# A change to a kernel

A Trainium2 kernel in Tile. Each change is traced through the code before it is run; then its result is given, and at the end why.

## The inputs

From the reference program:

~~~python
D_MODEL = 1024
BATCH = 1
SEQ = 1024
DEPTH = 1
CHUNK = 64
SUB = 16
N_SUB = CHUNK // SUB
EPS = 1e-6
A_HEADS = 8
A_DK = 128
A_KEY = A_HEADS * A_DK
A_DV = D_MODEL // A_HEADS
B_HEADS = 4
B_KEY = D_MODEL // 2
B_DK = B_KEY // B_HEADS
B_DV = D_MODEL // B_HEADS
B_RANK = 16
B_GATE_NORM = 16.0
C_HEADS = 8
C_DK = 128
C_KEY = C_HEADS * C_DK
C_DV = D_MODEL // C_HEADS
C_CONV = 4
C_QKV = 2 * C_KEY + D_MODEL
D_FF = 4 * D_MODEL
N_BRANCH = 3
SPLITS = (A_KEY, A_KEY, D_MODEL, D_MODEL,
          B_KEY, B_KEY, D_MODEL, B_RANK, D_MODEL,
          C_QKV, C_HEADS, C_HEADS, D_MODEL,
          N_BRANCH * D_MODEL)
N_IN = 2 * A_KEY + 2 * D_MODEL + 2 * B_KEY + 2 * D_MODEL + B_RANK + C_QKV + 2 * C_HEADS + D_MODEL + N_BRANCH * D_MODEL
_first_inputs = first_inputs
_narrow_inputs = first_inputs
D_MIX = D_MODEL
HEAD_DIM = 64
A_WIDTH = 3 * D_MIX // 8
A_HEADS_2 = A_WIDTH // HEAD_DIM
A_BLOCK = 128
B_WIDTH = 3 * D_MIX // 8
B_HEADS_2 = B_WIDTH // HEAD_DIM
def setup_inputs(seed=0):
    out = dict(first_inputs(seed))
    for name, value in second_inputs(seed + 1).items():
        if name != "x":
            out[name + "_2"] = value
    return out
def setup_inputs(seed=0):
    import zlib
    import numpy as np
    out = dict(_drawn_inputs(seed))
    spreads = {}
    factors = {'norm_mix_g_2': 8.0,
     'a_v_norm_g_2': 8.0,
     'a_spatial_w_2': 2.679,
     'a_spatial_b_2': 8.0,
     'b_conv_b_2': 8.0,
     'b_rg_w_2': 8.0,
     'b_rg_b_2': 64.0,
     'b_ig_w_2': 7.202,
     'b_ig_b_2': 64.0,
     'b_lambda_2': 4.785,
     'c_a_re_2': 64.0,
     'c_a_im_2': 39.048,
     'c_log_dt_2': 6.667,
     'c_b_re_2': 58.112,
     'c_b_im_2': 59.992,
     'c_c_re_2': 57.696,
     'c_c_im_2': 60.248,
     'c_glu_w_2': 7.092,
     'c_glu_b_2': 8.0,
     'mix_out_norm_g_2': 8.0,
     'norm_ffn_g_2': 8.0,
     'router_group_w_2': 4.708,
     'router_group_b_2': 8.0,
     'router_expert_w_2': 5.799,
     'router_expert_b_2': 64.0,
     'expert_w_gate_2': 4.708,
     'expert_w_up_2': 4.353,
     'expert_w_down_2': 4.366,
     'final_norm_g_2': 8.364}
    for name, (base, spread) in spreads.items():
        noise = np.random.default_rng([zlib.crc32(name.encode()), seed]).standard_normal(out[name].shape)
        drawn = base * np.exp(spread * noise) if base else spread * noise
        out[name] = jnp.asarray(drawn.astype(out[name].dtype))
    for name, factor in factors.items():
        out[name] = (out[name] * factor).astype(out[name].dtype)
    return out
~~~

## The kernel

This version passes the check below. Parts that the changes do not touch are left out, as marked.

~~~python
import math
from contextlib import ExitStack
import concourse.bass as bass
import concourse.tile as tile
from concourse import mybir
from concourse._compat import with_exitstack
import concourse._compat as _compat
def _quiet(msg, *args, **kwargs):
    pass
_compat.warn_once_per_call_stack = _quiet
_compat.log.warn_once_per_call_stack = _quiet
F32 = mybir.dt.float32
F32R = mybir.dt.float32r
I32 = mybir.dt.int32
U32 = mybir.dt.uint32
AF = mybir.ActivationFunctionType
OP = mybir.AluOpType
AX = mybir.AxisListType
PSUM = bass.MemoryType.PSUM
DRAM = bass.MemoryType.DRAM
POOL = mybir.EngineType.Pool
PE = mybir.EngineType.PE
T = 1024
D = 1024
NT = 8
EPS = 1e-6
PASSES = ((0, 0), (0, 1), (1, 0))
def bcast_rows(ap, n, parts=128):
    return bass.AP(tensor=ap.tensor, offset=ap.offset, ap=[[0, parts], [1, n]])
class Kern:
# ... lines 31 to 37 stand in the diff
        s.clk = 0.0
        s.cst = ctx.enter_context(tc.tile_pool(name="cst", bufs=1))
        s.dr = ctx.enter_context(tc.tile_pool(name="dr", bufs=1, space=DRAM))
        s.pp = ctx.enter_context(tc.tile_pool(name="pp", bufs=1, space=PSUM))
        s.consts()
    def emit(s, name, ap, view=None):
        if name in s.dbg:
            d = s.dbg[name]
            s.nc.sync.dma_start(view(d) if view else d, ap)
    def pool(s, name, side=None):
        return s.tc.tile_pool(name=name, bufs=1, side=side, reuse_waits="tile")
    def mm(s, out, a, b, start=True, stop=True, **kw):
        n, m = math.prod(b.shape[1:]), math.prod(a.shape[1:])
        s.clk += (max(n, 2 * m) if b.dtype == F32R else 4 * max(n, m)) / 2400.0
        return s.nc.tensor.matmul(out, a, b, start=start, stop=stop, **kw)
    def tr(s, out, a, ident):
        s.clk += 0.107
        return s.nc.tensor.transpose(out, a, ident)
    def psd(s):
        return s.pp.tile([128, 512], F32, name="pd", tag="pd", bufs=4)
    def psl(s):
        return s.pp.tile([128, 512], F32, name="pl", tag="pl", bufs=2)
    def pss(s):
        return s.pp.tile([128, 512], F32, name="ps", tag="ps", bufs=1)
    def pst(s):
        return s.pp.tile([128, 512], F32, name="pt", tag="pt", bufs=1)
    def consts(s):
        nc, cst = s.nc, s.cst
        with s.pool("cw") as w:
            fi = w.tile([128, 128], I32, name="fi")
            nc.gpsimd.iota(fi, pattern=[[1, 128]], base=0, channel_multiplier=0)
            pi = w.tile([128, 128], I32, name="pi")
            nc.gpsimd.iota(pi, pattern=[[0, 128]], base=0, channel_multiplier=1)
            xo = w.tile([128, 128], I32, name="xo")
            nc.vector.tensor_tensor(xo, fi, pi, op=OP.bitwise_xor)
            xf = w.tile([128, 128], F32, name="xf")
            nc.vector.tensor_copy(xf, xo)
            df = w.tile([128, 128], I32, name="df")
            nc.gpsimd.iota(df, pattern=[[1, 128]], base=0, channel_multiplier=-1)
            dff = w.tile([128, 128], F32, name="dff")
            nc.vector.tensor_copy(dff, df)
            s.ident = cst.tile([128, 128], F32, name="ident")
            nc.vector.tensor_scalar(s.ident, dff, 0.0, None, op0=OP.is_equal)
            s.ge = cst.tile([128, 128], F32, name="ge")
            nc.vector.tensor_scalar(s.ge, dff, 0.0, None, op0=OP.is_ge)
            s.mneg = cst.tile([128, 128], F32, name="mneg")
            nc.vector.tensor_scalar(s.mneg, s.ge, 1.0, 1e30, op0=OP.subtract, op1=OP.mult)
            s.ones = cst.tile([128, 128], F32, name="ones")
            nc.vector.memset(s.ones, 1.0)
            s.gt = gt = cst.tile([128, 128], F32, name="gt")
            nc.vector.tensor_scalar(gt, dff, 0.0, None, op0=OP.is_gt)
            s.lev = {}
            for h in (1, 2, 4, 8, 16):
                a = w.tile([128, 128], F32, name="lva", bufs=2)
                nc.vector.scalar_tensor_tensor(a, xf, float(h), gt, op0=OP.is_ge, op1=OP.mult)
                m = cst.tile([128, 128], mybir.dt.uint8, name=f"lv{h}")
                nc.vector.scalar_tensor_tensor(m, xf, float(2 * h), a, op0=OP.is_lt, op1=OP.mult)
                s.lev[h] = m
        s.mhalf = cst.tile([128, 16], F32, name="mhalf")
        nc.vector.memset(s.mhalf, -0.5)
    def rsqrt(s, out, in_, scale, eps, n):
        nc = s.nc
        nc.vector.tensor_scalar(out, in_, scale, eps, op0=OP.mult, op1=OP.add)
        nc.gpsimd.tensor_tensor(out, out, s.mhalf[:, :n], op=OP.pow)
    def split(s, dst, src, n):
        s.nc.scalar.copy(dst[:, 0], src)
        s.nc.vector.tensor_sub(dst[:, 1], src, dst[:, 0].bitcast(F32))
    def piece(s, parts, k, at=None):
        raw = s.wp.tile([128, 512], F32, name="wr", tag="wr", bufs=2)
        off = 0
        for ap in parts:
            n = ap.shape[2]
            s.nc.sync.dma_start(raw.rearrange("p (k n) -> p k n", k=k)[:, :, off:off + n], ap)
            off += n
        if at is None:
            at = s.wp, "wh", 3
        if isinstance(at, tuple):
            wp, tag, bufs = at
            w = wp.tile([128, 2, 512], F32R, name="wh", tag=tag, bufs=bufs)
        else:
            w = at
# ... lines 119 to 124 left out
    def wcols(s, ap, *ranges, at=(None,) * 4):
        v = ap.rearrange("(k p) n -> p k n", p=128)
        return [s.piece([v[:, 2 * kp:2 * kp + 2, a:a + n] for a, n in ranges], 2, at[kp])
                for kp in range(4)]
# ... lines 129 to 131 left out
    def g_dense_ch(s, hT, W, evac, ths=(0, 1), ns=(0, 1)):
        acc = {}
        for kp in range(4):
            for n in ns:
                for th in ths:
                    if kp == 0:
                        acc[n, th] = s.psd()
                    ps = acc[n, th]
                    for k in range(2):
                        for i, (a, b) in enumerate(PASSES):
                            s.mm(ps, W[kp][:, a, k, n * 128:(n + 1) * 128], hT[th][:, b, 2 * kp + k, :],
                                 start=(kp == 0 and k == 0 and i == 0), stop=(kp == 3 and k == 1 and i == 2))
                        if k == 0:
                            yield
                    if kp == 3:
                        with s.tc.high_priority(s.PRI):
                            evac(n, th, ps)
                    yield
    def g_dense_tok(s, hT, W, evac, tps=range(4)):
# ... lines 151 to 172 left out
    def dense_ch(s, *a, **k):
        s.run(s.g_dense_ch(*a, **k))
# ... lines 175 to 219 left out
        for g in range(2):
            pt = s.psl()
            for k in range(4):
                nc.tensor.transpose(pt[:, k * 128:(k + 1) * 128],
                                    src[:, (4 * g + k) * 128:(4 * g + k + 1) * 128], s.ident)
            pv = pt.rearrange("p (k t) -> p k t", k=4)
            hi = dst[:, 0, 4 * g:4 * g + 4, t4 * 128:(t4 + 1) * 128]
            nc.scalar.copy(hi, pv)
            nc.vector.tensor_sub(dst[:, 1, 4 * g:4 * g + 4, t4 * 128:(t4 + 1) * 128], pv,
                                 hi.bitcast(F32))
    def phase0(s, hT):
        nc, A = s.nc, s.A
        g = s.wk.tile([128, D], F32, name="gain0", tag="Gc", bufs=1)
        nc.scalar.dma_start(g, bcast_rows(A["ln_mix_pre"], D))
        x = A["x"][0].rearrange("(t p) d -> t p d", p=128)
        def norm(t):
            xt = s.wc.tile([128, D], F32, name="xt", tag="wc", bufs=3)
            nc.sync.dma_start(xt, x[t])
            h = s.wc.tile([128, D], F32, name="h0", tag="ic", bufs=4)
            r = s.wk.tile([128, 1], F32, name="r0", tag="css", bufs=3)
            nc.scalar.activation(h, xt, AF.Square, accum_out=r)
            s.rsqrt(r, r, 1.0 / D, EPS, 1)
            nc.vector.scalar_tensor_tensor(h, xt, r, g, op0=OP.mult, op1=OP.mult)
            return h
        h = norm(0)
        for t in range(NT):
            nxt = norm(t + 1) if t < NT - 1 else None
            s.to_T(h, hT[t // 4], t % 4)
            h = nxt
            yield
    OFF = dict(a_q=0, a_f=1024, a_i=2048, a_g=3072, b_q=4096, b_k=4608, b_v=5120, b_gk=6144,
               b_g=6160, c_q=7184, c_k=8208, c_v=9232, c_a=10256, c_b=10264, c_g=10272,
               m=11296)
    def phase1(s):
        nc, tc, A = s.nc, s.tc, s.A
        O = s.OFF
        w_in = A["w_in"][0]
        yT_d = s.dr.tile([D, T], F32, name="yT_d")
        with ExitStack() as es:
            hp = es.enter_context(s.pool("hT1"))
            hT = [hp.tile([128, 2, 8, 512], F32R, name=f"hT{i}") for i in range(2)]
            s.wc = es.enter_context(s.pool("wc"))
            wk = es.enter_context(s.pool("wk"))
            s.wk = wk
            s.nb_d = s.dr.tile([32, 1024], F32, name="nb_d")
            s.yb_d = s.dr.tile([32, 1024], F32, name="yb_d")
            s.Y = s.wc.tile([128, 8, 128], F32, name="Y")
            nc.gpsimd.memset(s.Y, 0.0)
            s.x = s.phase0(hT)
            for t in range(4):
                next(s.x)
            s.params1()
            with tc.manual_schedule(engines={PE}):
                s.units(hT, w_in, yT_d)
        return yT_d
    def units(s, hT, w_in, yT_d):
        O = s.OFF
        free = s.free = dict(ic=4, ia=3, G=2, Gc=1, V=1)
        s.flag = flag = set()
        QC, QF, QA, QB = [], [], [], []
        s.yacc = {}
        on = s.on
        def ready(tag, n):
            return lambda: free[tag] >= n
        def flush(j):
            if {("A", 2 * j), ("A", 2 * j + 1), ("B", j), ("C", 2 * j), ("C", 2 * j + 1)} <= flag:
                QF.append(s.flush_y(j, yT_d))
        def gate(key, tag, off_g, off_m, onorm):
            def fn():
                free[tag] -= 1
                G = yield from s.gates(hT, w_in, off_g, off_m, onorm, tag, 2 if tag == "G" else 1)
                flag.add(key)
                s.Gs[key] = G
            return ready(tag, 1), fn
        s.Gs = {}
        P0 = dict(h=0, j=0, hh=0)
        V0 = s.wk.tile([128, 2, 2, 512], F32R, name="V0", tag="V", bufs=1)
        blocks = []
        def first():
            free["ic"] -= 2
            free["ia"] -= 3
            P = P0
            W1 = s.wcols(w_in, (O["c_q"], 128), (O["c_k"], 128),
                         at=(V0[:, 0], V0[:, 1], (s.wk, "wa", 2), (s.wk, "wa", 2)))
            W2 = s.wcols(w_in, (O["a_q"], 128), (O["a_f"], 128), at=(None, None, None, (s.wk, "G", 2)))
            outs, ev1 = s.conv_block((0, 8))
            qkf, ev2 = s.branch_a(0)
            n = 0
            for W, ev in ((W1, ev1), (W2, ev2)):
                for _ in s.g_dense_ch(hT, W, ev, ths=(0,)):
                    n += 1
                    if n % 8 == 6:
# ... lines 312 to 322 stand in the diff
                h = 2 * j + hh
                P = dict(h=h, j=j, hh=hh) if h else P0
                def cqk(P=P, h=h):
                    free["ic"] -= 2
                    W = s.wcols(w_in, (O["c_q"] + h * 128, 128), (O["c_k"] + h * 128, 128))
                    outs, ev = s.conv_block((h, 8 + h))
                    yield from s.g_dense_ch(hT, W, ev)
                    P["q"], P["k"] = outs
                    QC.append(s.chain_c(P, flush))
                def cv(P=P, h=h):
                    free["ic"] -= 1
                    W = s.wcols(w_in, (O["c_v"] + h * 128, 128))
                    outs, ev = s.conv_block((16 + h,))
                    yield from s.g_dense_ch(hT, W, ev, ns=(0,))
                    P["v"], = outs
                    flag.add(("cv", h))
                def aqf(h=h, j=j, hh=hh):
                    free["ia"] -= 3
                    W = s.wcols(w_in, (O["a_q"] + h * 128, 128), (O["a_f"] + h * 128, 128))
                    qkf, ev = s.branch_a(h)
                    yield from s.g_dense_ch(hT, W, ev)
                    QA.append(s.gla(qkf, ("A", h), j, hh * 128, 128, hh * 128, 0.5, True, flush))
                def v(j=j, off=O["a_i"], key="VA"):
                    free["V"] -= 1
                    s.V = yield from s.v_block(hT, w_in, off + j * 256)
                    flag.add((key, j))
                if h:
                    blocks.append((ready("ic", 2), cqk))
                blocks.append((ready("ic", 1), cv))
                if hh == 0:
                    blocks.append((ready("V", 1), v))
                if h:
                    blocks.append((ready("ia", 3), aqf))
                blocks += [gate(("GA", h), "G", O["a_g"] + h * 128, O["m"] + h * 128, on["hgrn_onorm"]),
                           gate(("GC", h), "Gc", O["c_g"] + h * 128, O["m"] + 2048 + h * 128,
                                on["gdn_onorm"])]
            def bqk(j=j):
                free["ia"] -= 3
                qkf = yield from s.branch_b(hT, w_in, j)
                QA.append(s.gla(qkf, ("B", j), j, 0, 256, 0, 128.0 ** -0.5, False, flush))
            blocks.append((lambda: free["ia"] >= 3 and "fB" in flag, bqk))
            for e in range(2):
                blocks.append(gate(("GB", j, e), "G", O["b_g"] + j * 256 + e * 128,
                                   O["m"] + 1024 + j * 256 + e * 128,
                                   on["gla_onorm"][:, e * 128:(e + 1) * 128]))
            blocks.append((ready("V", 1), lambda v=v, j=j: v(j, O["b_v"], "VB")))
        s.drive(blocks, [QC, QF, QA, QB])
        print("CLK", s.clk, "IDLE", s.idle)
    def params1(s):
        nc, A, cst = s.nc, s.A, s.cst
        wk = s.wk
        lg = wk.tile([128, 8], F32, name="lg")
        nc.scalar.dma_start(lg, A["hgrn_lb_logits"][0].rearrange("(h p) -> p h", p=128))
        e = wk.tile([128, 8], F32, name="lbe")
        nc.vector.tensor_sub(e, lg, lg)
        nc.scalar.activation(e, e, AF.Exp)
        r = wk.tile([128, 8], F32, name="lbr")
        nc.vector.reciprocal(r, e)
        nc.vector.tensor_mul(e, e, r)
        lb = wk.tile([128, 8], F32, name="lb")
        nc.vector.tensor_sub(lb, e, e)
        nc.vector.tensor_scalar(lb, lb, 0.0, 1.0, op0=OP.max, op1=OP.min)
        s.lb_half = cst.tile([128, 8], F32, name="lb_half")
        nc.vector.tensor_scalar(s.lb_half, lb, -0.5, 0.5, op0=OP.mult, op1=OP.add)
        s.lb_nhalf = cst.tile([128, 8], F32, name="lb_nhalf")
        nc.vector.tensor_scalar(s.lb_nhalf, lb, 0.5, -0.5, op0=OP.mult, op1=OP.add)
        s.lb_off = cst.tile([128, 8], F32, name="lb_off")
        nc.vector.tensor_add(s.lb_off, s.lb_half, lb)
        s.on = {}
        for n, w in (("hgrn_onorm", 128), ("gla_onorm", 256), ("gdn_onorm", 128)):
            t = cst.tile([128, w], F32, name=n)
            nc.scalar.dma_start(t, bcast_rows(A[n], w))
            s.on[n] = t
        s.gkb = cst.tile([128, 4], F32, name="gkb")
        nc.scalar.dma_start(s.gkb, A["gla_b_gk"][0].rearrange("(h p) -> p h", p=128))
        s.cw = cst.tile([128, 4, 24], F32, name="cw")
        for i in range(4):
            nc.scalar.dma_start(s.cw[:, i], A["gdn_conv"][0][i].rearrange("(c p) -> p c", p=128))
    def small1(s, hT, w_in, QB):
        nc, A, cst, wk = s.nc, s.A, s.cst, s.wk
        O = s.OFF
        raw = s.wc.tile([128, 8, 32], F32, name="wsr", tag="be", bufs=1)
        v = w_in.rearrange("(k p) n -> p k n", p=128)
        nc.scalar.dma_start(raw[:, :, 0:16], v[:, :, O["b_gk"]:O["b_gk"] + 16])
        nc.scalar.dma_start(raw[:, :, 16:32], v[:, :, O["c_a"]:O["c_a"] + 16])
        ws = s.wc.tile([128, 2, 256], F32R, name="wss", tag="br", bufs=1)
        s.split(ws, raw.rearrange("p k n -> p (k n)"), 256)
        s.free["G"] -= 1
        sm = s.wk.tile([32, T], F32, name="sm", tag="G", bufs=2)
        for th in range(2):
            ps = s.psl()
            for k in range(8):
                for i, (a, b) in enumerate(PASSES):
                    s.mm(ps[:32], ws[:, a, k * 32:(k + 1) * 32], hT[th][:, b, k, :],
                         start=(k == 0 and i == 0), stop=(k == 7 and i == 2))
            yield 0.0
            nc.vector.tensor_copy(sm[:, th * 512:(th + 1) * 512], ps[:32])
        s.sm = sm
        yield 2.0
        pt = s.pst()
        for c in range(8):
            s.tr(pt[:, c * 32:(c + 1) * 32], sm[:, c * 128:(c + 1) * 128],
                                s.ident[:32, :32])
        ab = wk.tile([128, 2, 8, 8], F32, name="cab")
        pv = pt[:, :256].rearrange("p (c n) -> p c n", c=8)
        for i in range(2):
            nc.vector.tensor_copy(ab[:, i].rearrange("p h c -> p c h"), pv[:, :, 16 + 8 * i:24 + 8 * i])
        dtb = wk.tile([128, 2, 8], F32, name="dtb")
        nc.scalar.dma_start(dtb[:, 0], bcast_rows(A["gdn_dt_bias"], 8))
        nc.scalar.dma_start(dtb[:, 1], bcast_rows(A["gdn_a_log"], 8))
        ea = wk.tile([128, 8], F32, name="ea")
        nc.scalar.activation(ea, dtb[:, 1], AF.Exp)
        xa = wk.tile([128, 8, 8], F32, name="xa")
        nc.vector.tensor_add(xa, ab[:, 0], dtb[:, 0, :, None].to_broadcast([128, 8, 8]))
        u = wk.tile([128, 8, 8], F32, name="xu")
        nc.scalar.activation(u, xa, AF.Abs)
        nc.scalar.activation(u, u, AF.Exp, scale=-1.0)
        nc.scalar.activation(u, u, AF.Ln, bias=1.0)
        nc.vector.scalar_tensor_tensor(u, xa, 0.0, u, op0=OP.max, op1=OP.add)
        la = xa.rearrange("p h c -> p (h c)")
        nc.vector.scalar_tensor_tensor(la.rearrange("p (h c) -> p h c", h=8), u, -1.0,
                                       ea[:, :, None].to_broadcast([128, 8, 8]),
                                       op0=OP.mult, op1=OP.mult)
        s.beta = cst.tile([128, 64], F32, name="beta")
        nc.scalar.activation(s.beta, ab[:, 1].rearrange("p h c -> p (h c)"), AF.Tanh, scale=0.5)
        nc.vector.tensor_scalar(s.beta, s.beta, 0.5, 0.5, op0=OP.mult, op1=OP.add)
        yield 6.0
        pb = s.pss()
        s.mm(pb[:, :64], s.ge, la)
        s.mm(pb[:, 64:128], s.ones, la)
        s.bcol = cst.tile([128, 64], F32, name="bcol")
        nc.vector.tensor_copy(s.bcol, pb[:, :64])
        s.alast = cst.tile([128, 64], F32, name="alast")
        nc.scalar.activation(s.alast, pb[:, 64:128], AF.Exp)
        s.kds = cst.tile([128, 64], F32, name="kds")
        nc.vector.tensor_sub(s.kds, pb[:, 64:128], s.bcol)
        nc.scalar.activation(s.kds, s.kds, AF.Exp)
        s.nbe = cst.tile([128, 64], F32, name="nbe")
        nc.scalar.activation(s.nbe, s.bcol, AF.Exp)
        nc.vector.scalar_tensor_tensor(s.nbe, s.nbe, -1.0, s.beta, op0=OP.mult, op1=OP.mult)
        s.hbeta = cst.tile([128, 64], F32, name="hbeta")
        nc.vector.tensor_scalar(s.hbeta, s.beta, 0.5, None, op0=OP.mult)
        s.rows = s.dr.tile([2, 64, 128], F32, name="rows")
        yield 2.0
        pr = s.pst()
        s.tr(pr[:64, 0:128], s.bcol, s.ident)
        s.tr(pr[:64, 128:256], s.beta, s.ident)
        rw = s.wc.tile([64, 256], F32, name="rw", tag="oc", bufs=1)
        nc.vector.tensor_copy(rw, pr[:64, :256])
        for i in range(2):
            nc.scalar.dma_start(s.rows[i], rw[:, i * 128:(i + 1) * 128])
        QB.append(s.decay_b())
        yield 4.0
    def decay_b(s):
        nc, A, wk = s.nc, s.A, s.wk
# ... lines 478 to 484 stand in the diff
            mn = []
            for th in range(2):
                ps = s.psl()
                s.mm(ps, gw[:, h * 128:(h + 1) * 128], s.sm[:16, th * 512:(th + 1) * 512])
                nc.scalar.activation(fs[th], ps, AF.Abs, bias=s.gkb[:, h:h + 1])
                mn.append(wk.tile([128, 512], F32, name="gmn", tag="tmp2", bufs=2))
                nc.vector.tensor_scalar(mn[th], ps, s.gkb[:, h:h + 1], 0.0, op0=OP.add, op1=OP.min)
            nc.scalar.activation(f, f, AF.Exp, scale=-1.0)
            nc.scalar.activation(f, f, AF.Ln, bias=1.0)
            for th in range(2):
                nc.gpsimd.tensor_sub(fs[th], mn[th], fs[th])
            nc.scalar.activation(f, f, AF.Exp, scale=1.0 / 16.0)
            yield s.W_FB
            nc.scalar.dma_start(s.fB[h], f)
        s.free["G"] += 1
        s.flag.add("fB")
    def gates(s, hT, w_in, off_g, off_m, onorm, tag="G", bufs=2):
        nc, wk = s.nc, s.wk
        G = wk.tile([128, 8, 128], F32, name="G", tag=tag, bufs=bufs)
        W = s.wcols(w_in, (off_g, 128), (off_m, 128))
        ob = onorm[:, None, :].to_broadcast([128, 2, 128])
        def ev(tp, ps):
            t = wk.tile([128, 2, 256], F32, name="tg", tag="te", bufs=s.B_TE)
            nc.scalar.activation(t, ps, AF.Tanh, scale=0.5)
            nc.gpsimd.tensor_scalar(t[:, :, 128:], t[:, :, 128:], 1.0, None, op0=OP.add)
            nc.gpsimd.tensor_mul(t[:, :, 128:], t[:, :, 128:], ob)
            nc.vector.scalar_tensor_tensor(t[:, :, :128], t[:, :, :128], 1.0, ps[:, :, :128],
                                           op0=OP.add, op1=OP.mult)
            nc.vector.tensor_mul(G[:, 2 * tp:2 * tp + 2], t[:, :, :128], t[:, :, 128:])
        yield from s.g_dense_tok(hT, W, ev)
        return G
    def finish(s, y, po, cs, dv, G, gc, rho, osc, first):
        nc, wk = s.nc, s.wk
        n = len(cs)
        sq = wk.tile([128, 512], F32, name="osq", tag="tmp2", bufs=2)
        nc.scalar.activation(sq[:, :n * dv], po, AF.Square)
        ss = wk.tile([128, 4], F32, name="oss", bufs=3)
        nc.vector.tensor_reduce(ss[:, :n], sq[:, :n * dv].rearrange("p (c d) -> p c d", c=n),
                                axis=AX.X, op=OP.add)
        r = wk.tile([128, 4], F32, name="orr", bufs=3)
        if rho is not None:
            nc.vector.tensor_mul(ss[:, :n], ss[:, :n], rho)
            nc.vector.tensor_mul(ss[:, :n], ss[:, :n], rho)
        s.rsqrt(r[:, :n], ss[:, :n], osc * osc / dv, EPS, n)
        if rho is not None:
            nc.vector.scalar_tensor_tensor(r[:, :n], r[:, :n], osc * 0.25, rho, op0=OP.mult, op1=OP.mult)
        else:
            nc.vector.tensor_scalar(r[:, :n], r[:, :n], osc * 0.25, None, op0=OP.mult)
        pv = po.rearrange("p (c d) -> p c d", c=n)
        tmp = None if first else wk.tile([128, 512], F32, name="oy", tag="tmp2", bufs=2)
        for i, c in enumerate(cs):
            dst = y[:, c, gc:gc + dv] if first else tmp[:, i * dv:(i + 1) * dv]
            for e in range(dv // 128):
                x = slice(e * 128, (e + 1) * 128)
                nc.vector.scalar_tensor_tensor(dst[:, x], pv[:, i, x], r[:, i:i + 1], G[e][:, c],
                                               op0=OP.mult, op1=OP.mult)
        if not first:
            yv = y[:, cs[0]:cs[0] + n, gc:gc + dv]
            nc.gpsimd.tensor_add(yv, yv, tmp[:, :n * dv].rearrange("p (c d) -> p c d", c=n))
    def gla(s, qkf, key, j, vc, dv, gc, osc, first, flush):
        nc, wk, flag, free = s.nc, s.wk, s.flag, s.free
        q, k, f = qkf
        AT = wk.tile([128, 8, 128], F32, name="AT", tag="wa", bufs=2)
        idb = s.ident[:, None, :].to_broadcast([128, 4, 128])
        yield 2.5
        for g in range(2):
            ps = s.psl()
            for c in range(4):
                x = slice((4 * g + c) * 128, (4 * g + c + 1) * 128)
                s.mm(ps[:, c * 128:(c + 1) * 128], k[:, x], q[:, x])
            nc.vector.tensor_mul(AT[:, 4 * g:4 * g + 4], ps.rearrange("p (c i) -> p c i", c=4), idb)
        nc.vector.tensor_mul(q, q, f)
        yield s.W_Q0
        tot = f
        h = 1
        while h <= 64:
            if h <= 16:
                ps = s.psl()
                m = 64 // h
                for c in range(8):
# ... lines 565 to 601 left out
        KT = wk.tile([128, 8, 128], F32, name="KT", tag="wa", bufs=2)
# ... lines 603 to 608 left out
        if key[0] == "A":
            need = {("VA", j), ("G" + key[0], key[1])}
# ... lines 611 to 614 left out
        G = [s.Gs[x] for x in sorted(need) if x[0] != "VA" and x[0] != "VB"]
# ... lines 616 to 620 left out
        for c in range(8):
# ... lines 622 to 638 left out
            if c % n == n - 1:
                s.finish(s.yacc[j], po, list(range(c - n + 1, c + 1)), dv, G, gc, None, osc, first)
# ... lines 641 to 644 left out
        free["G"] += len(G)
# ... lines 646 to 648 left out
        flush(j)
    def v_block(s, hT, w_in, off):
        nc, wk = s.nc, s.wk
        V = wk.tile([128, 8, 256], F32, name="V", tag="V", bufs=1)
        W = s.wcols(w_in, (off, 256))
        yield from s.g_dense_tok(hT, W, lambda tp, ps: nc.scalar.copy(V[:, 2 * tp:2 * tp + 2], ps))
        return V
    def branch_a(s, h):
        nc, wk = s.nc, s.wk
# ... lines 658 to 672 left out
    def branch_b(s, hT, w_in, j):
        nc, wk, O = s.nc, s.wk, s.OFF
        W = s.wcols(w_in, (O["b_q"] + j * 128, 128), (O["b_k"] + j * 128, 128))
# ... lines 676 to 681 left out
        yield from s.g_dense_ch(hT, W, ev)
        return q, k, f
    def flush_y(s, j, yT_d):
        nc, wk = s.nc, s.wk
        y = s.yacc[j]
        yield s.W_FL
# ... lines 688 to 699 left out
        nc, wk = s.nc, s.wk
# ... lines 701 to 711 left out
    def conv_block(s, cis):
        nc, wk = s.nc, s.wk
        outs = []
        R = {}
        def ev(n, th, ps):
# ... lines 717 to 719 left out
            if th == 1:
                outs.append(s.conv_silu(R[n], cis[n], n))
        return outs, ev
    def tok_ss(s, src, keep, ss):
        nc, wk = s.nc, s.wk
# ... lines 725 to 735 left out
    def prep_c(s, P):
        nc, wk = s.nc, s.wk
# ... lines 738 to 743 left out
        be = s.wc.tile([128, 8, 128], F32, name="be", tag="be", bufs=1)
# ... lines 745 to 751 left out
        yield s.W_PC
        Kt = s.wc.tile([128, 8, 128], F32, name="Kt", tag="wc", bufs=3)
        ss = wk.tile([128, 8], F32, name="css", bufs=3)
        yield from s.tok_ss(k, Kt, ss)
# ... lines 756 to 760 left out
        yield from s.tok_ss(q, None, ss)
# ... lines 762 to 788 left out
        nc, wk = s.nc, s.wk
# ... lines 790 to 800 left out
        nc, wk = s.nc, s.wk
# ... lines 802 to 805 left out
        pr = s.wc.tile([128, 8, 32], F32, name="prd", bufs=1)
# ... lines 807 to 818 left out
        nc, wk = s.nc, s.wk
# ... lines 820 to 872 left out
    def chain_c(s, P, flush):
        nc, wk, h, j, hh, flag = s.nc, s.wk, P["h"], P["j"], P["hh"], s.flag
        yield from s.prep_c(P)
        yield lambda: ("cv", h) in flag
        yield from s.prep_v(P)
# ... lines 878 to 891 left out
        for c in range(8):
# ... lines 893 to 901 left out
            else:
# ... lines 903 to 907 left out
                yield s.W_R
# ... lines 909 to 935 left out
        flush(j)
# ... lines 937 to 940 left out
    def residual(s, pool, row, x_src, x_dst, gpost, gnext, hT, t, hr=2):
# ... lines 942 to 955 left out
    def phase2(s, hp, yT_d, x1_d):
        nc, tc, A = s.nc, s.tc, s.A
        w = A["w_out"][0].rearrange("(k p) n -> p k n", p=128)
        yv = yT_d.rearrange("(k p) t -> p k t", p=128)
        hT = [None, None]
        with s.pool("pw") as pw, s.pool("p2") as pl:
            yT = [hp.tile([128, 2, 8, 512], F32R, name="yT", tag="hT", bufs=2) for _ in range(2)]
            W = []
            for k in range(8):
                for kw in {0: (0, 1, 2, 3), 4: (4, 5, 6, 7)}.get(k, ()):
                    W.append([s.piece([w[:, kw:kw + 1, nh * 512:(nh + 1) * 512]], 1,
# ... lines 967 to 989 left out
    def phase3(s, hp, hT, x1_d, x2_d):
        nc, tc, A = s.nc, s.tc, s.A
# ... lines 992 to 994 left out
        with s.pool("p3") as pl:
            acc = pl.tile([128, 8, D], F32, name="acc")
            ups = {}
            def expand(fb):
# ... lines 999 to 1008 left out
                s.dense_ch(hT, s.wcols(up, (fb * 256, 256)), ev)
# ... lines 1010 to 1024 left out
            def rows(fb, nh, at=None):
                return [s.piece([dv[:, 2 * fb + k:2 * fb + k + 1, nh * 512:(nh + 1) * 512]], 1, at)
# ... lines 1027 to 1059 left out
    def s5_tables(s, pl):
        nc, A, cst = s.nc, s.A, s.cst
# ... lines 1062 to 1074 left out
        are, aim, dt = k[:, 0], k[:, 1], k[:, 2]
# ... lines 1076 to 1141 left out
        W = pl.tile([128, 2, 8, 8, 16], F32, name="s5W", tag="s5W", bufs=1)
# ... lines 1143 to 1208 left out
    def phase4(s, hp, hT, x2_d, x3_d, hn_d, next_pools):
        nc, tc, A = s.nc, s.tc, s.A
        pl = s.p4
# ... lines 1212 to 1255 left out
        s.dense_ch(hT, s.wcols(w, (1536, 256)),
# ... lines 1257 to 1272 left out
        s.dense_ch(hT, s.wcols(w, (768, 256)), ev_b(0))
        hs = [s.rglru(pl, t4, bx[m], m, cw, cb, rgb, igb, m4, gw) for m in range(2)]
        s.dense_ch(hT, s.wcols(w, (1024, 256)), ev_b(2))
        hs.append(s.rglru(pl, t4, bx[2], 2, cw, cb, rgb, igb, m4, gw))
        s.dense_ch(hT, s.wcols(w, (1280, 256)), ev_b(4))
        for m in range(3):
            nc.vector.tensor_mul(hs[m], hs[m], bg[m])
            yB.append(hs[m])
# ... lines 1281 to 1306 left out
        s.dense_ch(hT, s.wcols(w, (384, 256)), ev_a(0))
        s.dense_ch(hT, s.wcols(w, (640, 128), (0, 128)), ev_a(2))
# ... lines 1309 to 1320 left out
        s.dense_ch(hT, s.wcols(w, (128, 256)), ev_a(4))
        yA = []
        for m in range(3):
# ... lines 1324 to 1336 left out
            yA.append(u)
# ... lines 1338 to 1366 left out
    def s5_front(s, pl, t4, e, cx):
# ... lines 1368 to 1409 left out
        for i in range(2):
# ... lines 1411 to 1418 left out
            S.append(ov)
        def back(dcol, glb):
# ... lines 1421 to 1446 left out
            for g in range(2):
# ... lines 1448 to 1456 left out
                yg.append(yc)
            out = []
            for n in range(2):
# ... lines 1460 to 1473 left out
                out.append(y)
            return out
        return back
    def project(s, hp, t4, e9, yA, yB, yC, x2_d, x3_d, hn_d, next_pools):
        nc, tc, A, pl = s.nc, s.tc, s.A, s.p4
# ... lines 1479 to 1482 left out
        wr = pl.tile([128, 8, 20], F32, name="wr")
# ... lines 1484 to 1522 left out
        def partial(ks, r):
            for cb in range(4):
                x = slice(cb * 256, (cb + 1) * 256)
                acc = [s.psd() for _ in range(4)]
                for kk in (ks[:2], ks[2:]):
                    if not kk:
                        continue
                    W = s.piece([w[:, kk[0]:kk[-1] + 1, x]], len(kk))
# ... lines 1531 to 1541 left out
        for t in range(8):
            o1.append(t4("o1"))
# ... lines 1544 to 1551 left out
                raw = s.wp.tile([128, 512], F32, name="wr", tag="wr", bufs=2)
# ... lines 1553 to 1627 left out
    def route(s, lg, lo, hi, tl):
# ... lines 1629 to 1642 left out
        G = lg[:, lo:hi, 0:4]
        first_max(G, gm, ohg)
        ge = tl("gex", n, 4)
        V.tensor_sub(ge, G, gm[:, :, None].to_broadcast([128, n, 4]))
# ... lines 1647 to 1727 left out
    def load(s, n, after=None):
        A, P = s.A, s.parts
        while len(P) < min(n, 100):
# ... lines 1731 to 1744 left out
            P.append(t)
# ... lines 1746 to 1751 left out
    def moe(s, hn_d, y_d):
        nc, tc, A = s.nc, s.tc, s.A
        V = nc.vector
        with s.pool("me") as pl:
# ... lines 1756 to 1850 left out
            with tc.manual_schedule(engines={POOL}):
                x = {e: [first(e)] for e in range(2)}
                for e in range(2):
                    x[e].append(second(e))
# ... lines 1855 to 1886 left out
    def combine(s, y_d):
        nc, tc, A = s.nc, s.tc, s.A
        V = nc.vector
        with s.pool("p7") as pl:
# ... lines 1891 to 1893 left out
            for t in range(8):
                x = s.parts[96 + t // 2][:, t % 2]
                ys = []
                for i in range(2):
                    y = pl.tile([128, D], F32, name=f"yg{i}", bufs=4)
                    nc.sync.dma_start(y, y_d[i * T + t * 128:i * T + t * 128 + 128])
                    ys.append(y)
# ... lines 1901 to 1916 left out
    def second(s, ds, yT_d, x1_d, x2_d, x3_d, hn_d, y_d):
        with ExitStack() as es:
# ... lines 1919 to 1924 left out
            def next_pools():
                ds.close()
                s.rw.append(es.enter_context(s.pool("rwa")))
# ... lines 1928 to 1930 left out
            s.rw.append(es.enter_context(s.pool("rwb")))
# ... lines 1932 to 1937 left out
_INS = [
    "x", "ln_mix_pre", "ln_mix_post", "ln_mlp_pre", "ln_mlp_post", "w_in", "hgrn_lb_logits", "gla_w_gk",
# ... lines 1940 to 1947 left out
def kernel(**inputs):
    import numpy as _np
    import concourse.bacc as _bacc
    from concourse.bass_utils import run_bass_kernel_spmd as _run
# ... lines 1952 to 1964 left out
~~~

## The check

Each version is built for the chip and then run in the instruction-level simulator with its race detector on. The run must end, and the outputs must be finite and agree with the reference within bounds. A version can fail by a data race, a semaphore race, a deadlock, NaN or inf, wrong values, a read of memory that it has not written, or a refusal by the build. The simulator fills memory that was never written with NaN and refuses most reads of bytes that still belong to an earlier tile. Tile gives a tile its slot at its first write; tiles of one tag take their slots in the order in which the code first writes them, while other ready work may be reordered; a deadlock over slots is found when the kernel is built. The race detector takes semaphore waits and drains, with what follows from them, as order. Queue order serves between TensorE's matmuls and transposes, except in the row-tile case below; on another engine it does not order a compute instruction's write after an earlier compute instruction's read, whatever the distance. It also counts as data races, when nothing orders them, two engines on one PSUM bank and 32-partition quadrant, reads included; two matmuls from different row tiles of one tiling mode into one bank and quadrant; and two Pool instructions in which different Q7 cores both read or both write the same 16 partitions, the cores being counted from each operand's start partition. A wait on an engine's compute instruction covers its earlier compute instructions. Most reads of SBUF or PSUM bytes last written under another tensor's name are refused, padding included.

## Change 1, to the kernel above

~~~diff
--- before.py
+++ after.py
@@ -31,7 +31,7 @@
     PRI, PRC = 4000, 8000
     AHEAD = 6
     W_Q0, W_LV, W_S, W_FI, W_T, W_H, W_BI = 3.0, 2.2, 1.0, 4.5, 1.3, 1.0, 40.0
-    W_FL, W_PC, W_R, W_FB = 12.0, 14.0, 1.0, 8.0
+    W_FL, W_PC, W_R, W_FB, W_F0 = 12.0, 14.0, 1.0, 16.0, 10.0
     B_RAW, B_TE, LATE, B_RW, ROUTE, EARLY = 2, 2, 2, (10, 4), 6, 6
     def __init__(s, ctx, tc, A, out, dbg):
         s.ctx, s.tc, s.nc, s.A, s.out, s.dbg = ctx, tc, tc.nc, A, out, dbg or {}
@@ -312,11 +312,11 @@
                         next(s.x)
                     yield
             QC.append(s.small1(hT, w_in, QB))
+            yield from s.g_dense_ch(hT, W2, ev2, ths=(1,))
+            QA.append(s.gla(qkf, ("A", 0), 0, 0, 128, 0, 0.5, True, flush))
             yield from s.g_dense_ch(hT, W1, ev1, ths=(1,))
             P["q"], P["k"] = outs
             QC.append(s.chain_c(P, flush))
-            yield from s.g_dense_ch(hT, W2, ev2, ths=(1,))
-            QA.append(s.gla(qkf, ("A", 0), 0, 0, 128, 0, 0.5, True, flush))
         blocks.append((None, first))
         for j in range(4):
             for hh in range(2):
@@ -478,7 +478,7 @@
         gw = s.wc.tile([16, 512], F32, name="gw", tag="oc", bufs=1)
         nc.scalar.dma_start(gw, A["gla_w_gk"][0])
         s.fB = s.dr.tile([4, 128, T], F32, name="fB")
-        yield 3.0
+        yield s.W_F0
         for h in range(4):
             f = s.wc.tile([128, T], F32, name="fb", tag="raw", bufs=s.B_RAW)
             fs = [f[:, th * 512:(th + 1) * 512] for th in range(2)]
~~~

### Trace

1. Hunks in order:
   - Constants: `W_FB` becomes 16.0 and a new `W_F0 = 10.0` is added. Only generator delays change.
   - `first()`: the `ths=(1,)` half of W2 and the `QA.append(s.gla(qkf, ("A", 0), ...))` now precede the `ths=(1,)` half of W1 and its `chain_c`. Tags touched include `wa` (2), `wh` (3), `G` (2), `V`, and PSUM `pd`, `pl`.
   - `decay_b`: `yield 3.0` becomes `yield s.W_F0`.

2. Constants: five names are given five values, `12.0, 14.0, 1.0, 16.0, 10.0`. `W_F0` is read only as `yield s.W_F0`, next to `yield s.W_FB`. Both only place later steps. A later decay_b delays `s.flag.add("fB")`, on which `bqk` waits with `"fB" in flag`. The flag is still set, so this closes.

3. Weights held across the swap: `at=(V0[:, 0], V0[:, 1], (s.wk, "wa", 2), (s.wk, "wa", 2))` puts W1[2] and W1[3] in both `wa` slots. W2 has three `wh` tiles and one `G` slot.
   - `small1` also takes a `G` slot for `sm`. W2[3] plus `sm` makes two of two. W2's early finish only frees its slot sooner, so this closes.
   - `W1[kp]` is read at trip kp, so W1[2] is last read at kp=2, n=1 and W1[3] at kp=3, n=1.

4. Is the accumulation disturbed? Each dense call takes two new `pd` tiles at kp=0 with `start=True` and evacuates them at kp=3. Four buffers serve. The outputs go to different lists (`outs`, `qkf`), and `P["q"], P["k"] = outs` still follows both W1 halves. Closed.

5. Does the earlier gla need anything W1 still holds? Its first tile is `AT = wk.tile([128, 8, 128], F32, name="AT", tag="wa", bufs=2)`. In the old order every W1 matmul had been emitted before gla was queued. Now W1's second half comes after the append, and no entry of `free` counts `wa`. AT's slot therefore needs W1[2] (or W1[3]) released, which needs matmuls not yet emitted.

6. Is that only a wait? gla emits two groups of products into `s.psl()`, and each group is read by `nc.vector.tensor_mul(AT[:, 4 * g:4 * g + 4], ps..., idb)`.
   - `pl` has `bufs=2`, so groups 0 and 1 hold both buffers until AT can be written.
   - After `yield s.W_Q0`, level h=1 takes a third `ps = s.psl()`. Its first write must wait for group 0's `tensor_mul`, hence for AT's slot, hence for W1[2]'s last matmul.
   - PE sits in `tc.manual_schedule(engines={PE})`, so its code order is taken to be kept. If the third `pl` writer precedes W1's kp=2 n=1 matmuls on PE, the cycle closes: PE write → `pl` release → AT write → `wa` release → later PE matmul. The writes of that level are in omitted lines; being PSUM scratch at `psl`, PE is the presumed writer.

7. Do the delays let it get there?
   - A W1 step is three float32r matmuls of 512 columns: 3 × 512/2400 = 0.64 on `s.clk`.
   - The half has 4 kp × 2 n × 2 k = 16 steps, 10.2 in all. W1[2] is finished after step 12, at 7.7 of dense work.
   - gla waits 2.5, about 4 steps (kp=0). Its eight fp32 products add 8 × 4×128/2400 = 1.7, which is its own work.
   - It then waits `W_Q0 = 3.0`, about 5 more steps. Level h=1 comes near step 9, at the start of kp=2, before step 12.

8. Could other work fill those delays? `small1` is queued before W2's second half.
   - Its two groups of 24 matmuls cost 5.1 each, and its waits 2, 6 and 2 before its last work roughly fit within W2's 10.2 of dense steps plus that work. Little remains for the W1 half.
   - `decay_b` now waits 10.0, so it does not fill the gap either.
   - Any other `psl` user emitted after AT's groups would meet the same blocked buffers.
   - The body of `drive`, which decides when a due step is emitted, is left out. Reading the yields as delays on `s.clk` is an inference.

9. Other places: V0 is released later, but the block `v` waits in the list after `cv`, behind all of `first`, so W1's last V0 reads are emitted before V is written. `KT` also has tag `wa` and comes after AT, with no earlier claim. No new operand appears, so engine legality is unchanged.

10. Weighing: the arithmetic is intact and only slot order changed. The leading fault is AT asking for a `wa` slot while W1's readers lie later on PE, with `pl`'s two buffers stuck behind AT. The count places the third `pl` use about three steps too early, so a slot deadlock found at build is expected. The remaining doubt is the unseen `drive` pacing and level body.

Verdict before the run: it deadlocks (chance of passing: 29 in 100).

### Result

The version deadlocked.

~~~text
DeadlockException: Deadlock detected!
Tile prd_3001 (needed by I-3002, InstMemset from kernel.py::807) is waiting for a slot of tag 'prd' (without tag= or offset=, a tile's tag is its name) of pool 'wc' (bufs=1); all of that tag's slots are held by prd_1348.
Tile wh_849 (needed by I-850, InstTensorCopy from kernel.py::122) is waiting for a slot of tag 'wh' (without tag= or offset=, a tile's tag is its name) of pool 'wp' (bufs=3); all of that tag's slots are held by wh_834, wh_839, wh_844.
Tile wr_1024 (needed by I-1025, InstDMACopy from kernel.py::110) is waiting for a slot of tag 'wr' (without tag= or offset=, a tile's tag is its name) of pool 'wp' (bufs=2); all of that tag's slots are held by wr_1019, wr_847.
Tile AT_670 (needed by I-699, InstTensorTensor from kernel.py::555) is waiting for a slot of tag 'wa' of pool 'wk' (bufs=2); all of that tag's slots are held by wh_279, wh_285.
Tile pl_722 (needed by I-723, InstMatmult from kernel.py::52) is waiting for a slot of tag 'pl' (without tag= or offset=, a tile's tag is its name) of pool 'pp' (bufs=2); all of that tag's slots are held by pl_694, pl_700.
Tile be_2536 (needed by I-2537, InstDMACopy from kernel.py::745) is waiting for a slot of tag 'be' (without tag= or offset=, a tile's tag is its name) of pool 'wc' (bufs=1); all of that tag's slots are held by be_824.
If the tiles on a line above must be live at the same time, raise bufs= for their tag or give some of them another tag.
  line 1960, in kernel: with tile.TileContext(nc) as tc:
~~~

## Trying a fix

Steps 5 and 6 found it: AT_670 waits for `wa` slots held by W1's wh_279 and wh_285, while pl_722 waits behind pl_694 and pl_700. The half finished first must hold `wa`. The moved W1 half likely also holds `decay_b`'s `raw` slots, a like risk.

~~~diff
--- before.py
+++ after.py
@@ -301,6 +301,7 @@
             P = P0
             W1 = s.wcols(w_in, (O["c_q"], 128), (O["c_k"], 128),
+                         at=(None, None, None, (s.wk, "G", 2)))
+            W2 = s.wcols(w_in, (O["a_q"], 128), (O["a_f"], 128),
                          at=(V0[:, 0], V0[:, 1], (s.wk, "wa", 2), (s.wk, "wa", 2)))
-            W2 = s.wcols(w_in, (O["a_q"], 128), (O["a_f"], 128), at=(None, None, None, (s.wk, "G", 2)))
             outs, ev1 = s.conv_block((0, 8))
             qkf, ev2 = s.branch_a(0)
@@ -316,4 +317,5 @@
             QA.append(s.gla(qkf, ("A", 0), 0, 0, 128, 0, 0.5, True, flush))
             yield from s.g_dense_ch(hT, W1, ev1, ths=(1,))
+            flag.add("cqk0")
             P["q"], P["k"] = outs
             QC.append(s.chain_c(P, flush))
@@ -480,4 +482,5 @@
         s.fB = s.dr.tile([4, 128, T], F32, name="fB")
         yield s.W_F0
+        yield lambda: "cqk0" in s.flag
         for h in range(4):
             f = s.wc.tile([128, T], F32, name="fb", tag="raw", bufs=s.B_RAW)
~~~

All W2 matmuls now precede `gla`, so both `wa` slots come free without any later PE work. W1 keeps three `wh` slots and one of two `G` slots; `sm` takes the other. The flag holds `decay_b` until W1's evacuations are emitted, so its `raw` tile cannot block `pl` ahead of them. The doubts are whether the unseen `drive` accepts a condition from QB, and what tags the omitted level and convolution lines use. Passing is likelier than not. Chance of passing: 76 in 100.

The patched version passed the check.

The run confirms that the patched version builds and passes the check; it was not run on a chip. The new `wa` placement cures the fault and keeps the swap. `yield lambda: "cqk0" in s.flag` rests on a guess about left-out lines and was not tested alone; it adds order not shown to be needed and can give up overlap of `decay_b` with W1's half. "must hold `wa`" is too strong: another tag for AT could also serve.

## Why change 1 failed

The rule comes from the code's tags and the build's message: a tile is first written only when a slot of its tag is free, and a slot is freed only by its holder's last use. Under `tc.manual_schedule(engines={PE})` that last use cannot pass a PE instruction ahead of it that waits, here through `pl` and AT's write, on the same slot. Before the change both W1 halves were emitted ahead of gla's append, so the `wa` readers came earlier on PE.

On a chip. The build stops while the instructions are being ordered, so no program exists and nothing reaches a chip.

The trace in hindsight. Steps 5 and 6 decided it. Step 7 says "W1[2] is finished after step 12, at 7.7 of dense work"; with four steps for each kp the twelfth step is right, and 12 × 0.64 = 7.68. Its estimate of the h=1 level near step 9 rests on the left-out `drive`; the failing run settles only that a `pl` matmul came before the release. Step 6 presumed that this writer was PE, and the message shows a matmul. Step 9 held `V0` harmless, and the message names no V wait. The patched version gives `V0` and the `wa` slots to W2.

To carry over. When a change moves a generator's start ahead of the last matmuls of preloaded weights, check whether a tile that it writes shares the weights' tag, and whether PE's fixed order puts an instruction that waits on that tile's write, directly or through a PSUM slot, before those matmuls.
